# A change to a kernel

A Trainium2 kernel in raw Bass. Each change is traced through the code before it is run; then its result is given, and at the end why.

## The inputs

From the reference program:

~~~python
D_MODEL = 1024
BATCH = 1
SEQ = 2048
DEPTH = 1
D_MIX = D_MODEL
HEAD_DIM = 64
W_A = D_MIX // 4
W_B = D_MIX // 4
W_C = D_MIX - W_A - W_B
N_HEADS_A = W_A // HEAD_DIM
N_Q_HEADS = W_C // HEAD_DIM
GQA_GROUP = 4
N_KV_HEADS = N_Q_HEADS // GQA_GROUP
KV_W = N_KV_HEADS * HEAD_DIM
CHUNK = 128
CONV_WIDTH = 31
CONV_PAD = CONV_WIDTH // 2
WINDOW = 128
BLOCK = 128
N_BUCKETS = 32
MAX_DISTANCE = 128
LN_EPS = 1e-5
NEG_INF = -1e30
DEEPNORM_ALPHA = (2 * DEPTH) ** 0.25
DEEPNORM_BETA = (8 * DEPTH) ** -0.25
SPLITS = (W_A, W_A, W_A,
          W_B, W_B, W_B,
          W_C, KV_W, KV_W, W_C)
D_IN = 3 * W_A + 3 * W_B + 2 * W_C + 2 * KV_W
ATTN_WIDTH = 3 * D_MODEL // 4
N_ATTN_HEADS = ATTN_WIDTH // HEAD_DIM
CONV_WIDTH_2 = D_MODEL - ATTN_WIDTH
MIX_WIDTH = ATTN_WIDTH + CONV_WIDTH_2
IN_WIDTH = 4 * ATTN_WIDTH + 4 * CONV_WIDTH_2
CONV_K = 3
DILATED_PATTERNS = ((128, 1), (512, 4), (2048, 16))
ROPE_THETA = 10000.0
NORM_EPS = 1e-6
_drawn_inputs = setup_inputs
def setup_inputs(seed=0):
    out = dict(first_inputs(seed))
    for name, value in second_inputs(seed + 1).items():
        if name != "x":
            out[name + "_2"] = value
    return out
def setup_inputs(seed=0):
    import zlib
    import numpy as np
    out = dict(_drawn_inputs(seed))
    spreads = {}
    factors = {'gmlp_ln_g': 7.308,
     'gmlp_ln_b': 8.0,
     'b_spatial': 3.601,
     'conv_b': 8.0,
     'conv_ln_g': 6.17,
     'conv_ln_b': 8.0,
     'attn_sink': 64.0,
     'rel_bias': 3.238,
     'norm_pre_g_2': 3.735,
     'norm_post_g_2': 46.444}
    for name, (base, spread) in spreads.items():
        noise = np.random.default_rng([zlib.crc32(name.encode()), seed]).standard_normal(out[name].shape)
        drawn = base * np.exp(spread * noise) if base else spread * noise
        out[name] = __import__('jax').numpy.asarray(drawn.astype(out[name].dtype))
    for name, factor in factors.items():
        out[name] = (out[name] * factor).astype(out[name].dtype)
    return out
~~~

## The kernel

This version passes the check below. Parts that the changes do not touch are left out, as marked.

~~~python
import itertools
import concourse.bass as bass
from concourse import mybir
F32 = mybir.dt.float32
FR = mybir.dt.float32r
FH = mybir.dt.float16
BF = mybir.dt.bfloat16
ALU = mybir.AluOpType
ACT = mybir.ActivationFunctionType
S, D = 2048, 1024
NT = S // 128
NEG = -1e30
# ... lines 13 to 15 left out
PATTERNS = (1, 4, 16)
STRIPES = {1: 16, 4: 4, 16: 1}
PSCALE = 1024.0
VW = 194
PW = 132
# ... lines 21 to 23 left out
    def up(self, by=1):
        self.n += by
        return self.h, by
    def at(self, k):
        return self, (self.base + k if k > 0 else 0)
# ... lines 29 to 32 left out
        self.e, self.seen = e, {}
    def wait_ge(self, sem, value):
        if self.seen.get(sem, 0) < value:
            self.seen[sem] = value
            self.e.wait_ge(sem.h, value)
def two_block_program(nc, A, out, ctx, stack):
    pe, act, dve, pool, sp = (Engine(e) for e in (nc.tensor, nc.scalar, nc.vector, nc.gpsimd, nc.sync))
# ... lines 40 to 43 left out
    def sem(name):
        if name not in named:
            kind = kind_of(name)
            old = spare.get(kind)
            named[name] = old.pop() if old else Sem(ctx.enter_context(nc.semaphore(f"{name}_{next(serial)}")))
            named[name].base = named[name].n
        return named[name]
    def sems(name, n):
        return [sem(f"{name}{i}") for i in range(n)]
# ... lines 53 to 67 left out
    def scratch(name, shape, dt=F32):
        return nc.dram_tensor("scr_" + name, shape, dt, kind="Internal").ap()
    def f(ap):
        return ap.bitcast(F32)
    def sb(name, shape, dt=F32, scope=ctx):
        return scope.enter_context(nc.sbuf_tensor(name, shape, dt))
    def sbs(name, n, shape, dt=F32, scope=ctx):
        return [sb(f"{name}{i}", shape, dt, scope) for i in range(n)]
# ... lines 76 to 101 left out
        for dst, src in ((ident[:], A["c_ident"]), (gT[:], A["ln_in_g"].rearrange("(t p) -> p t", p=128)),
                         (bT[:], A["ln_in_b"].rearrange("(t p) -> p t", p=128))):
            nc.sync.dma_start(dst, src, allow_slow_non_contiguous=True).then_inc(*c_first.up(16))
    def sp_other_constants():
        pairs = [(sink[:], A["attn_sink"].partition_broadcast(128).rearrange("p a h -> p (a h)")),
# ... lines 107 to 112 left out
        for dst, src in pairs:
            nc.sync.dma_start(dst, src, allow_slow_non_contiguous=True).then_inc(*c_rest.up(16))
    nc.gpsimd.memset(power[:], -0.5).then_inc(*g_set.up())
    def products(dst, a, b, n):
        ins = None
        for k in range(n):
            (ah, al), (bh, bl) = a(k), b(k)
            for m, (x, y) in enumerate(((ah, bh), (ah, bl), (al, bh))):
                ins = nc.tensor.matmul(dst, x, y, start=k == 0 and m == 0, stop=k == n - 1 and m == 2)
# ... lines 122 to 166 left out
    def pe_dense(kind, step, g, n, wts, xh, xl, bank):
# ... lines 168 to 171 left out
        if kind == "n":
            i = 2 * g + step
            for u in range(2):
                ss = slice(256 * i + 128 * u, 256 * i + 128 * u + 128)
                ins = products(bank[:, 256 * u:256 * u + 256], lambda k: (xh[:, k, ss], xl[:, k, ss]), lambda k: (wh[:, k, :], wl[:, k, :]), 8)
            return ins
        for u in range(4):
            ss = slice(512 * g + 128 * u, 512 * g + 128 * u + 128)
            ins = products(bank[:, 128 * u:128 * u + 128], lambda k: (xh[:, k, ss], xl[:, k, ss]),
# ... lines 181 to 187 left out
    def norm_stage(tag, scope, src, gain, shift, gain_ready, x_ready, late, xh, xl, keep, wts, outs, heads, ones):
        begin()
        handed_over = hand_over() if late else ()
        x_in, v_out, h_out, l_out = sems("nx", 4), sems("vo", 2), sems("sh", 2), sems("sl", 2)
# ... lines 192 to 199 left out
        vo = sbs(f"{tag}vo", 2, [128, vt, vh, 194 if ones else 192], BF, scope)
        vr = sbs(f"{tag}vr", 2, [128, 512], F32, scope)
# ... lines 202 to 206 left out
        work = [("load", 0)]
# ... lines 208 to 236 left out
        def sp_fetch(g):
            for t in range(4):
# ... lines 239 to 241 left out
                elif t == 0:
                    for token in x_ready:
                        sp.wait_ge(*token)
                nc.sync.dma_start(xs[t][:], src[r:r + 128, :]).then_inc(*x_in[t].up(16))
# ... lines 246 to 279 left out
        def pe_program():
            for item in work:
                if item[0] == "turn":
# ... lines 283 to 285 left out
                    for k in range(8):
                        bank, before = turn_bank[g, k]
                        pe.wait_ge(*before)
                        for t in range(4):
                            ins = nc.tensor.transpose(bank[:, 128 * t:128 * t + 128], xs[t][:, 128 * k:128 * k + 128], ident[:])
                        ins.then_inc(*p_tr.up())
# ... lines 292 to 298 left out
        def act_program():
            take_over(act)
            for item in work:
                if item[0] == "load" and wts.chunks[item[1]]["fast"]:
                    wts.act_hi(item[1])
                elif item[0] == "turn":
                    g = item[1]
                    for k in range(8):
# ... lines 307 to 310 left out
                        bias = {} if shift is None else {"bias": shift[:, k:k + 1]}
                        nc.scalar.activation(xf[m % 2][:], bank[:], ACT.Identity, scale=gain[:, k:k + 1], **bias).then_inc(*a_turn.up())
                        act.wait_ge(*a_turn.now())
                        nc.scalar.activation(xh[:, k, 512 * g:512 * g + 512], xf[m % 2][:], ACT.Copy).then_inc(*a_xh.up())
                elif item[0] == "group":
                    _, n, g = item
                    for kind, step, mm, e, (bank, _) in steps[n, g]:
                        act.wait_ge(*p_mm.at(mm))
                        if kind == "f":
                            act.wait_ge(*h_out[(e - 1) % 2].at(16 * ((e - 1) // 2)))
                            act.wait_ge(*d_kl.at(e - 2))
# ... lines 322 to 328 stand in the diff
        def value_part(o, m):
            at = 64 * m + (2 if ones and m else 0)
# ... lines 331 to 354 left out
                            nc.vector.scalar_tensor_tensor(lbuf[(e - 1) % 2][:], bank[:], wts.chunks[n]["scale"], f(hbuf[(e - 1) % 2][:]),
                                                           ALU.mult, ALU.subtract).then_inc(*d_kl.up())
# ... lines 357 to 377 left out
        def sp_program():
# ... lines 379 to 382 left out
            for item in work:
# ... lines 384 to 389 left out
                elif item[0] == "group":
                    _, n, g = item
                    for kind, step, mm, e, _ in steps[n, g]:
                        i = index_of(kind, step, g)
                        if kind == "f":
                            hi_dst, lo_dst = outs[n](i)
# ... lines 396 to 398 left out
                            nc.sync.dma_start(lo_dst, f(lbuf[(e - 1) % 2][:])).then_inc(*l_out[(e - 1) % 2].up(16))
                        else:
# ... lines 401 to 407 stand in the diff
        act_program()
        pe_program()
    def conv_stage(scope, wts, first, xh, xl):
        begin()
        s_out, br_in, bo_out, cv_out = sems("sf", 3), sems("br", 2), sem("bo0"), sem("cv0")
        b_in = sems("ld", 5)
# ... lines 414 to 416 left out
        fbuf, tbuf = sbs("s1s", 3, [128, 512], F32, scope), sbs("s1st", 2, [128, 512], F32, scope)
        ain, acc = sb("ain", [128, S + 30], scope=scope), sb("acc", [128, S], scope=scope)
        oneh, relb, mrow = sb("oneh", [32, 512], scope=scope), sb("relb", [32, 8], scope=scope), sb("mrow", [8, 512], scope=scope)
        flip, brev, bout = sb("flip", [128, 128], scope=scope), sbs("brev", 2, [128, 384], F32, scope), sb("bout", [128, 384], scope=scope)
        chunks = ("conv", "cg", "bg", "conv", "ug", "ug")
        work, taps, n_bias, n_conv, n_ug = [], [], 0, -1, -1
# ... lines 423 to 446 left out
        for at, item in enumerate(work):
# ... lines 448 to 488 left out
        def act_program():
            for at, item in enumerate(work):
                if item[0] == "conv":
# ... lines 492 to 494 left out
                    cols = slice(15 + 512 * (i % 4), 527 + 512 * (i % 4))
                    if i < 4:
                        act.wait_ge(*d_tap.at(120 * c))
                        nc.scalar.activation(ain[:, cols], p["bank"][:], ACT.Copy, scale=0.5).then_inc(*a_cv.up())
# ... lines 499 to 514 left out
                elif item[0] == "tap" and item[3] == 0:
# ... lines 516 to 520 left out
                    nc.scalar.activation(acc[:, 512 * q:512 * q + 512], ain[:, 512 * q:512 * q + 512], ACT.Identity,
                                         scale=cw[:, c, 0:1], bias=cb[:, c:c + 1]).then_inc(*a_tap.up())
# ... lines 523 to 527 left out
        def dve_program():
            for at, item in enumerate(work):
                if item[0] == "conv":
                    _, c, i = item
                    cols = slice(15 + 512 * (i % 4), 527 + 512 * (i % 4))
# ... lines 533 to 556 left out
                elif item[0] == "tap" and item[3] > 0:
                    _, c, q, m = item
                    cols = slice(512 * q, 512 * q + 512)
# ... lines 560 to 572 left out
        def sp_program():
            for at, item in enumerate(work):
                if item[0] == "load":
                    wts.sp_load(item[1])
                elif item[0] in ("cg", "bg"):
                    p = plan[item]
                    sp.wait_ge(*d_si.at(p["k"]))
                    dst = natural(scg if item[0] == "cg" else sbg, 0, item[2])
# ... lines 581 to 591 left out
                elif item[0] == "bias":
# ... lines 593 to 601 left out
                    if 1 <= item[1] < 9:
# ... lines 603 to 605 left out
                        src = bass.AP(toep.tensor, h * 512, [[1, 128], [1, 384]])
# ... lines 607 to 612 left out
    def spatial_stage(scope, wts, first, xh, xl):
# ... lines 614 to 626 left out
        rows = {n: sb("row" + n, [128, 256], scope=scope) for n in ("ag", "ab", "cg", "cb")}
        work, open_ = [], [["ws", 0, 0]]
# ... lines 629 to 658 left out
        for at, item in enumerate(work):
# ... lines 660 to 868 left out
        bias = sb("bias", [128, 8, 384], scope=scope)
        kT = [sb(f"kT{n}", [128, S], FR, scope) for n in ("A", "B", "l")]
# ... lines 871 to 874 left out
        sm, pr = sbs("sm", 3, [128, 384], F32, scope), sbs("pr", 5, [128, 384], F32, scope)
# ... lines 876 to 878 left out
        q_in, g_in, k_in, b_in, v_in = sems("q", 2), sems("cg", 3), sems("k1", 4), sems("b1", 4), sems("v1", 4)
        p_s, p_pt, p_o = sem("p_s"), sem("p_pt"), sem("p_o")
        a_ph, a_ex, a_sk = sem("a_ph"), sem("a_ex"), sem("a_sk")
# ... lines 882 to 1192 left out
    def rope_stage(scope, wts, first, xh, xl):
# ... lines 1194 to 1200 left out
        for n in range(6):
            dst, r0, scale = ((q2h, q2l), 256 * n, -0.125) if n < 3 else ((k2h, k2l), 256 * (n - 3), 1.0)
# ... lines 1203 to 1273 left out
    def gate_stage(scope, wts, first, xh, xl):
# ... lines 1275 to 1307 left out
        def act_program():
            for x in tiles:
# ... lines 1310 to 1315 left out
                elif what in ("bt", "gate"):
                    act.wait_ge(*p_mm.at(x["mm"]))
                    act.wait_ge(*x["t_before"])
                    nc.scalar.activation(tbuf[x["t"]][:], bank[:], ACT.Tanh, scale=0.5).then_inc(*a_t.up())
# ... lines 1320 to 1324 left out
        def dve_program():
            for x in tiles:
# ... lines 1327 to 1331 left out
                elif what == "hd":
# ... lines 1333 to 1335 left out
                    own = uin[:, 2 + i4:6 + i4, :]
                    nc.vector.tensor_tensor(own, bank[:].rearrange("p (r l) -> p r l", r=4), own, ALU.mult).then_inc(*d_hc.up())
                    if x["i"] == 7:
# ... lines 1339 to 1344 left out
                        nc.vector.tensor_scalar(acc[:], taps[:, 0:S], cw2[:, c, 0:1], None, ALU.mult).then_inc(*d_cv.up())
                        for m in range(1, 3):
                            dve.wait_ge(*d_cv.now())
                            nc.vector.scalar_tensor_tensor(acc[:], taps[:, 128 * m:128 * m + S], cw2[:, c, m:m + 1], acc[:], ALU.mult, ALU.add).then_inc(*d_cv.up())
# ... lines 1349 to 1387 left out
        act_program()
        pe_program()
# ... lines 1390 to 1412 stand in the diff
        units = []
        for n, (j, d) in enumerate(pairs):
            nb = NT // d
# ... lines 1416 to 1420 left out
        for n, u in enumerate(fours):
            for x in units[u:u + 4]:
                x["of4"] = n
        work, later, mixing, n_mix = [], [], [], 0
        mixes, mixed = [], {}
# ... lines 1426 to 1432 stand in the diff
                if part_:
                    list_.append(("mix", entry[0], part_))
                if part_ == "G":
                    mixed[mixes[entry[0]]["j"], mixes[entry[0]]["q"]] = entry[0]
                if not entry[1]:
                    mixing.remove(entry)
        pair_parts, loading = [], []
        work += [("pair", 0, 4, k) for k in range(10)] + [("values", 0)] + [("pair", 0, 4, k) for k in range(10, 40)]
        def step(s):
# ... lines 1442 to 1449 left out
            if 0 <= s - 6 < N:
                work.append(("gather", s - 6))
                x = units[s - 6]
# ... lines 1453 to 1459 stand in the diff
            n, g = s // 16, s % 16
            j, d = pairs[n]
            step(s)
            mix_on(2 if (j, d) == (5, 16) else 4, work)
            if g == 6 and n + 1 < len(pairs):
# ... lines 1465 to 1482 left out
        for n in range(NT):
            if n + 1 < NT:
# ... lines 1485 to 1487 left out
            if n + 2 < NT:
# ... lines 1489 to 1491 left out
            mix_on(2, later)
        later.append(("finish", NT - 1))
# ... lines 1494 to 1500 stand in the diff
        OPS = {"B": 3, "D": 5, "F": 4, "G": 6}
        for item in work + later:
            if item[0] == "scores":
                x = units[item[1]]
                u = item[1]
# ... lines 1506 to 1517 stand in the diff
                x = units[item[1]]
                if x["g"] % 2 == 0:
                    on_act = x["d"] < 16 and x["g"] % 4 == 2
                    n_row[not on_act] += 1
                    o_bank = obk.take(a_row.at(n_row[0]) if on_act else d_row.at(n_row[1]))
# ... lines 1523 to 1529 stand in the diff
                if part_ == "A":
                    m["slot"], m["k"] = len(mix_order) % 2, len(mix_order)
# ... lines 1532 to 1535 left out
                if part_ in OPS:
                    mix_n[m["by"]] += OPS[part_]
                    after[item[1], part_] = (g_mix if m["by"] == "pool" else d_mix).at(mix_n[m["by"]])
                if part_ == "G":
                    y_n[m["by"]][m["slot"]] += 16
                    stored[item[1]] = (yp if m["by"] == "pool" else yo)[m["slot"]].at(y_n[m["by"]][m["slot"]])
        mix_of = {(m["j"], m["q"]): m["t"] for m in mixes}
        def blocks(x, d):
            return x.rearrange("p (r t l) -> p t r l", t=NT, l=8 * d)
        def stripes(x, d):
            return x.rearrange("(r t l) c -> r l t c", t=NT, l=8 * d)
# ... lines 1547 to 1559 stand in the diff
        def mix_views(m):
            c, k = cm[m["slot"]], m["slot"]
            src = [kept[m["j"] % 2][:, 4 * m["q"]:4 * m["q"] + 4, :], c[:, :, 0, :], c[:, :, 1, :]]
            heads = [x[:, :, 0:130].rearrange("p t (h c) -> p t h c", h=2) for x in src]
            return src, heads, ce[k][:, 3], [ce[k][:, n] for n in range(3)], cd[k]
        def mix_ops(eng, e, m, part_, done):
            src, heads, M, E, cdk = mix_views(m)
            t = m["t"]
            if part_ == "B":
                eng.wait_ge(*d_min.at(2 * m["min"]))
                for n in range(3):
                    e.tensor_tensor(E[n], M, src[n][:, :, 130:132], ALU.subtract).then_inc(*done.up())
            elif part_ == "D":
                eng.wait_ge(*a_mix.at(m["min"]))
                for n in range(3):
                    e.tensor_tensor(cdk[:, n], E[n], heads[n][:, :, :, 64], ALU.mult).then_inc(*done.up())
                eng.wait_ge(*done.now())
                e.tensor_tensor(M, cdk[:, 0], cdk[:, 1], ALU.add).then_inc(*done.up())
                eng.wait_ge(*done.now())
                e.tensor_tensor(M, M, cdk[:, 2], ALU.add).then_inc(*done.up())
            elif part_ == "F":
                eng.wait_ge(*d_rec.at(m["min"]))
                e.tensor_scalar(M, M, 0.5, None, ALU.mult).then_inc(*done.up())
                eng.wait_ge(*done.now())
                for n in range(3):
                    e.tensor_tensor(cdk[:, n], E[n], M, ALU.mult).then_inc(*done.up())
            elif part_ == "G":
                eng.wait_ge(*done.now())
                V = [h[:, :, :, 0:64] for h in heads]
                for n in range(3):
                    e.tensor_tensor(V[n], V[n], cdk[:, n].unsqueeze(3).to_broadcast([128, 4, 2, 64]), ALU.mult).then_inc(*done.up())
                eng.wait_ge(*done.now())
                e.tensor_tensor(V[0], V[0], V[1], ALU.add).then_inc(*done.up())
                eng.wait_ge(*done.now())
                e.tensor_tensor(V[0], V[0], V[2], ALU.add).then_inc(*done.up())
                gv = gt[m["slot"]][:].rearrange("p t (h c) -> p t h c", h=2)
                eng.wait_ge(*done.now())
                eng.wait_ge(*g_in[m["slot"]].at(16 * (m["k"] // 2 + 1)))
                e.tensor_tensor(gv, V[0], gv, ALU.mult).then_inc(*done.up())
        def mix_dst(m):
            return y2[512 * m["q"]:512 * m["q"] + 512, 128 * m["j"]:128 * m["j"] + 128].rearrange("(t p) c -> p t c", p=128)
        def pe_unit(item):
            if item[0] == "scores" and item[1] % 2 == 0:
                two = units[item[1]:item[1] + 2]
                x = two[1]
                j, d, buf = x["j"], x["d"], qk[x["j"] % 2]
                if j == 0:
                    for c in range(x["g"] // 4 + 1 if d == 16 else 4):
# ... lines 1608 to 1613 stand in the diff
                    pe.wait_ge(*before)
                for x in two:
                    for second in (False, True):
                        for hh in range(2):
# ... lines 1618 to 1632 stand in the diff
                for hh in range(2):
                    for c in range(x["nk"]):
                        ins = nc.tensor.transpose(bank[:, w * hh + 128 * c:w * hh + 128 * c + 128], p[:, hh, 128 * c:128 * c + 128], ident[:])
                ins.then_inc(*p_pt.up())
            elif item[0] == "gather":
                u, x = item[1], units[item[1]]
                w, nk, vt = x["w"], x["nk"], vr[x["n"] % 2]
# ... lines 1640 to 1646 left out
                for hh in range(2):
                    c0 = 130 * (x["g"] % 2) + 65 * hh
                    for c in range(nk):
                        pc = slice(w * hh + 128 * c, w * hh + 128 * c + 128)
                        for m, (a, v_at, n) in enumerate(((ph, 0, 65), (ph, 66, 64), (ph, 130, 64), (pl, 66, 64), (pl, 0, 65))):
                            vc = slice(VW * hh + v_at, VW * hh + v_at + n)
                            ins = nc.tensor.matmul(bank[:, c0:c0 + n], a[:, pc], vt[:, x["v0"] + c, vc],
                                                   start=c == 0 and m == 0, stop=c == nk - 1 and m == 4)
                ins.then_inc(*p_o.up())
        def act_unit(item):
            if item[0] == "turn":
                u, x = item[1], units[item[1]]
                act.wait_ge(*p_pt.at(u + 1))
                act.wait_ge(*p_o.at(u - 2))
                nc.scalar.activation(pth[u % 3][:, 0:2 * x["w"]], x["t"][0][:, 0:2 * x["w"]], ACT.Copy, scale=PSCALE).then_inc(*a_ph.up())
            elif item[0] == "exps":
# ... lines 1663 to 1671 stand in the diff
                    act.wait_ge(*p_o.at(u + 1))
                    act.wait_ge(*before_row(x))
                    nc.scalar.activation(rows_of(x), x["o"][0][:, 0:260].rearrange("p (g c) -> p g c", g=2), ACT.Copy).then_inc(*a_row.up())
            elif item[0] == "mix" and item[2] == "C":
                m = mixes[item[1]]
                act.wait_ge(*after[item[1], "B"])
                nc.scalar.activation(ce[m["slot"]][:, 0:3], ce[m["slot"]][:, 0:3], ACT.Exp).then_inc(*a_mix.up())
        def dve_unit(item):
            if item[0] == "scores":
# ... lines 1681 to 1691 stand in the diff
                w = 2 * x["w"]
                dve.wait_ge(*a_ph.at(u + 1))
# ... lines 1694 to 1699 left out
                    nc.vector.tensor_copy(rows_of(x), x["o"][0][:, 0:260].rearrange("p (g c) -> p g c", g=2)).then_inc(*d_row.up())
            elif item[0] == "mix":
# ... lines 1702 to 1708 stand in the diff
                    if m["k"] >= 2:
                        dve.wait_ge(*after[mix_order[m["k"] - 2], "G"])
                    nc.vector.tensor_tensor(M, src[0][:, :, 130:132], src[1][:, :, 130:132], ALU.min).then_inc(*d_min.up())
                    dve.wait_ge(*d_min.now())
                    nc.vector.tensor_tensor(M, M, src[2][:, :, 130:132], ALU.min).then_inc(*d_min.up())
# ... lines 1714 to 1716 left out
                if m["by"] == "dve" and part_ in OPS:
                    mix_ops(dve, nc.vector, m, part_, d_mix)
# ... lines 1719 to 1724 stand in the diff
                    pool.wait_ge(*p_s.at(fours[n - 3] + 4))
                for token in [q.at(160) for q in q0_in] if j == 0 else [qk_in[j % 2].at(160 * ((j + 1) // 2))]:
                    pool.wait_ge(*token)
                nc.gpsimd.tensor_copy(qd[n % 3][hh][:].rearrange("p t (r l) -> p t r l", l=8 * d), blocks(qk[j % 2][hh][:], d)[:, g:g + 4]).then_inc(*g_q.up())
            elif item[0] == "mix":
                m = mixes[item[1]]
                if m["by"] == "pool" and item[2] in OPS:
                    mix_ops(pool, nc.gpsimd, m, item[2], g_mix)
                    if item[2] == "G":
                        pool.wait_ge(*after[item[1], "G"])
                        nc.gpsimd.dma_start(mix_dst(m), gt[m["slot"]][:]).then_inc(*yp[m["slot"]].up(16))
        def sp_unit(item):
            if item[0] == "pair":
                _, j, parts, k = item
                c, hh, part_ = k // 10, k % 10 // 5, k % 5
                cols = slice(S // parts * c, S // parts * c + S // parts)
                done = q0_in[c] if parts > 1 else qk_in[j % 2]
                rows, own, buf = slice(128 * j + 64 * hh, 128 * j + 64 * hh + 64), slice(64 * hh, 64 * hh + 64), qk[j % 2]
                half = slice(64 * (part_ // 2), 64 * (part_ // 2) + 64)
# ... lines 1744 to 1750 stand in the diff
                    nc.sync.dma_start(f(buf[2 + hh][half, cols]), k2h[rows, cols]).then_inc(*done.up(16))
            elif item[0] == "values":
                n = item[1]
                j, d = pairs[n]
# ... lines 1755 to 1783 stand in the diff
            elif item[0] == "mix" and item[2] == "G" and mixes[item[1]]["by"] == "dve":
# ... lines 1785 to 1798 stand in the diff
        wait_all(hand_over([g_mix, *yp, *cm_in, *g_in]))
        scope.__exit__(None, None, None)
        with stack() as sc:
            wp.hi, wp.lo = (sb("wp" + n, [128, 8, D], FR, sc) for n in "hl")
            yn = sbs("yn", 3, [128, 768], F32, sc)
            yt = [[sb(f"y2t{n}{i}", [128, 8, 128], FR, sc) for n in "hl"] for i in range(3)]
            pg = sb("pg2", [128, D], scope=sc)
            xr, ybuf = sbs("x2r", 3, [128, D], F32, sc), sbs("yo", 3, [128, D], F32, sc)
            sq, ss = sb("sq", [128, 512], scope=sc), sb("ss", [128, 3, 4], scope=sc)
            pg_in, n_in, t_in, x_in, o2_out = sem("ld1"), sems("yn", 3), sems("y2", 3), sems("xr", 3), sems("out", 3)
# ... lines 1809 to 1817 left out
            def pe_out(item):
                if item[0] == "turn_out":
                    n = item[1]
                    for h, (k0, k) in enumerate(((0, 4), (4, 2))):
# ... lines 1822 to 1824 left out
                        for c in range(k):
                            ins = nc.tensor.transpose(bank[:, 128 * c:128 * c + 128], yn[n % 3][:, 128 * (k0 + c):128 * (k0 + c) + 128], ident[:])
                        ins.then_inc(*p_tr.up())
                elif item[0] == "project":
# ... lines 1829 to 1832 left out
                    for h in range(2):
                        bank, before = m_bank[n, h]
                        pe.wait_ge(*before)
                        pe.wait_ge(*wp.done(1 if h == 0 else 3))
                        cs = slice(512 * h, 512 * h + 512)
                        products(bank[:], lambda c: (yh[:, c, :], yl[:, c, :]), lambda c: (wp.hi[:, c, cs], wp.lo[:, c, cs]), 8).then_inc(*p_mm.up())
            def act_out(item):
                if item[0] == "split":
                    c = item[1]
                    act.wait_ge(*wp.landed(c))
                    nc.scalar.activation(wp.hi[:, :, wp.cols(c)], wp.raw[c % 2][:], ACT.Copy).then_inc(*a_wp.up())
                elif item[0] == "turn_out":
                    n = item[1]
                    for h, (k0, k) in enumerate(((0, 4), (4, 2))):
                        act.wait_ge(*p_tr.at(2 * n + h + 1))
                        act.wait_ge(*p_mm.at(2 * (n - 2)))
                        nc.scalar.activation(yt[n % 3][0][:, k0:k0 + k, :], t_bank[n, h][0][:, 0:128 * k].rearrange("p (k s) -> p k s", k=k), ACT.Copy).then_inc(*a_yh.up())
# ... lines 1850 to 1856 left out
            def dve_out(item):
                if item[0] == "split":
                    c = item[1]
                    dve.wait_ge(*a_wp.at(c + 1))
                    nc.vector.tensor_tensor(wp.lo[:, :, wp.cols(c)], wp.raw[c % 2][:], f(wp.hi[:, :, wp.cols(c)]), ALU.subtract).then_inc(*d_wp.up())
                elif item[0] == "turn_out":
                    n = item[1]
                    for h, (k0, k) in enumerate(((0, 4), (4, 2))):
                        dve.wait_ge(*a_yh.at(2 * n + h + 1))
                        nc.vector.tensor_tensor(yt[n % 3][1][:, k0:k0 + k, :], t_bank[n, h][0][:, 0:128 * k].rearrange("p (k s) -> p k s", k=k),
                                                f(yt[n % 3][0][:, k0:k0 + k, :]), ALU.subtract).then_inc(*d_yl.up())
# ... lines 1868 to 1895 left out
            def sp_out(item):
                if item[0] == "fetch":
                    n = item[1]
                    rows = slice(128 * n, 128 * n + 128)
# ... lines 1900 to 1902 left out
                    nc.sync.dma_start(yn[n % 3][:], y2[rows, :]).then_inc(*n_in[n % 3].up(16))
                    sp.wait_ge(*p_mm.at(2 * (n - 2)))
                    for dst, src in zip(yt[n % 3], (c2h, c2l)):
                        nc.sync.dma_start(f(dst[:, 6:8, :]), src[:, rows].rearrange("(c p) s -> p c s", p=128)).then_inc(*t_in[n % 3].up(16))
                    sp.wait_ge(*g_y2.at(n - 2))
                    nc.sync.dma_start(xr[n % 3][:], x1[rows, :]).then_inc(*x_in[n % 3].up(16))
# ... lines 1909 to 1914 left out
            nc.sync.dma_start(pg[:], A["norm_post_g_2"].partition_broadcast(128)).then_inc(*pg_in.up(16))
# ... lines 1916 to 1930 left out
    x = A["x"][0]
    ug = scratch("ug", [S, 256])
    yab = scratch("yab", [S, 512])
    sbg, scg = scratch("sbg", [S, 256]), scratch("scg", [S, 512])
    ycv = scratch("ycv", [256, S])
    qh, ql = scratch("qh", [512, S]), scratch("ql", [512, S])
    kh, kl = scratch("kh", [128, S]), scratch("kl", [128, S])
    v3 = scratch("v3", [S, 2 * 192], BF)
    x1 = scratch("x1", [S, D])
# ... lines 1940 to 1946 stand in the diff
    y2 = scratch("y2", [S, 768])
    def chunk(kind, cols, fast=False, scale=1.0):
        return dict(kind=kind, cols=cols, fast=fast, scale=scale)
# ... lines 1950 to 1955 left out
               chunk("n", [(AV, 256)]), chunk("n", [(CG + 256, 256)])]
    def keys_or_values(i):
# ... lines 1958 to 1964 stand in the diff
            return qh[r:r + 128, c:c + 512], ql[r:r + 128, c:c + 512]
        return dst
    with stack() as sc:
        xh, xl = sb("xh", [128, 8, S], FR, sc), sb("xl", [128, 8, S], FR, sc)
        wts = Weights("w1", sc, A["w_in"][0], chunks1)
# ... lines 1970 to 1978 left out
    with stack() as s1:
        Y = sb("Y", [128, NT, 512], scope=s1)
        wo_hi, wo_lo = (sb("wo" + n, [128, 8, D], FR, s1) for n in "hl")
# ... lines 1982 to 1988 left out
    chunks2 += [chunk("f", [(at + 256 * c, 256)]) for at in (Q2, K2) for c in range(3)]
    chunks2 += [chunk("f", [(H2, 128), (C2, 128)]), chunk("f", [(B2, 128), (GC2, 128)]), chunk("n", [(G2, 256)]),
# ... lines 1991 to 1997 stand in the diff
        with stack() as s2:
            norm_stage("b", s2, x1, g2T, None, REST, x1_done, True, xh, xl, False, wts, [values(c) for c in range(3)], (2, 4), True)
# ... lines 2000 to 2045 left out
~~~

## The check

Each version is built for the chip and then run in the instruction-level simulator with its race detector on. The run must end, and the outputs must be finite and agree with the reference within bounds. A version can fail by a data race, a semaphore race, a deadlock, NaN or inf, wrong values, a read of memory that it has not written, or a refusal by the build. The simulator fills memory that was never written with NaN and refuses most reads of bytes that still belong to an earlier tile.

## Change 1, to the kernel above

~~~diff
--- before.py
+++ after.py
@@ -322,7 +322,7 @@
                             nc.scalar.activation(hbuf[(e - 1) % 2][:], bank[:], ACT.Copy, scale=wts.chunks[n]["scale"]).then_inc(*a_kh.up())
                         else:
                             o, r = vo[(e - 1) % 2], vr[(e - 1) % 2]
-                            act.wait_ge(*v_out[(e - 1) % 2].at(16 * ((e - 1) // 2)))
+                            act.wait_ge(*v_out[(e - 1) % 2].at((48 if ones else 16) * ((e - 1) // 2)))
                             nc.scalar.activation(value_part(o, 0), value_view(bank), ACT.Copy).then_inc(*a_v.up())
                             act.wait_ge(*d_v.at(2 * e - 1))
                             nc.scalar.activation(value_part(o, 1), value_view(r), ACT.Copy).then_inc(*a_v.up())
@@ -401,7 +401,9 @@
                             sp.wait_ge(*d_v.at(2 * e))
                             if ones:
                                 sp.wait_ge(*g_one.at(2))
-                            nc.sync.dma_start(outs[n](i), vo[(e - 1) % 2][:].rearrange("p t h c -> p t (h c)")).then_inc(*v_out[(e - 1) % 2].up(16))
+                            src = vo[(e - 1) % 2][:].rearrange("p t h c -> p t (h c)")
+                            for m, dst in enumerate(outs[n](i)):
+                                nc.sync.dma_start(dst, src if m == 0 else src[:, m - 1, :]).then_inc(*v_out[(e - 1) % 2].up(16))
         sp_program()
         pool_program()
         dve_program()
@@ -1390,23 +1392,23 @@
     def dilated_stage(late_scope, out_dst):
         begin()
         kept = sbs("kept", 2, [128, NT, PW], F32, late_scope)
-        part_rows = sbs("prow", 2, [128, NT, PW], F32, late_scope)
         cm, gt = sbs("cm", 2, [128, 4, 2, PW], F32, late_scope), sbs("gt", 2, [128, 4, 128], F32, late_scope)
         ce, cd = sbs("ce", 2, [128, 4, 4, 2], F32, late_scope), sbs("cd", 2, [128, 4, 4, 2], F32, late_scope)
         wp = OutWeights("wp", late_scope, A["w_out_2"], 256, 2, None, None)
         scope = stack().__enter__()
-        qk = [[sb(f"qk{n}{i}", [128, S], FR, scope) for n in ("qA", "qB", "kA", "kB", "l")] for i in range(2)]
+        qk = [[sb(f"qk{n}{i}", [128, S], FR, scope) for n in ("qA", "qB", "kA", "kB", "lA", "lB")] for i in range(2)]
         qd = [sbs(f"qd{i}", 2, [128, 4, 128], FR, scope) for i in range(3)]
+        ob = sbs("ob", 4, [128, 4, PW], F32, scope)
         vr = sbs("v2", 2, [128, 16, 2 * VW], BF, scope)
-        sm, pr = sbs("s2m", 3, [128, 2, 256], F32, scope), sbs("p2r", 4, [128, 2, 256], F32, scope)
+        pr = sbs("p2r", 6, [128, 2, 256], F32, scope)
         pth, ptl = sbs("p2h", 3, [128, 512], FH, scope), sbs("p2l", 3, [128, 512], FH, scope)
-        mask = {d: sb(f"mask{d}", [128, 256], scope=scope) for d in PATTERNS}
-        m_in, qk_in, q0_in, v_in, o_out = sem("ld0"), sems("qk", 2), sems("qk0", 4), sems("v2", 2), sems("ob", 2)
+        mask = {d: sb(f"mask{d}", [128, 128 if d == 16 else 256], scope=scope) for d in PATTERNS}
+        m_in, qk_in, q0_in, v_in, o_out = sem("ld0"), sems("qk", 2), sems("qk0", 4), sems("v2", 2), sems("ob", 4)
         cm_in, g_in, yp, yo = sems("cm", 2), sems("gt", 2), sems("yp", 2), sems("yo", 2)
         p_s, p_pt, p_o = sem("p_s"), sem("p_pt"), sem("p_o")
         a_ph, a_ex, a_row, a_mix = sem("a_ph"), sem("a_ex"), sem("a_row"), sem("a_mix")
         d_mx, d_pl, d_row, d_min, d_rec, d_mix, d_mask = (sem("d_" + n) for n in ("mx", "pl", "row", "min", "rec", "mix", "mask"))
-        g_q, g_mix = sem("g_q"), sem("g_mix")
+        g_zero, g_q, g_mix = sem("g_zero"), sem("g_q"), sem("g_mix")
         ORDER = PATTERNS[::-1]
         pairs = [(j, d) for j in range(6) for d in (ORDER if j < 5 else ORDER[::-1])]
         N = 16 * len(pairs)
@@ -1426,7 +1428,7 @@
         def mix(j, quarter, final, delay, by, list_):
             t = len(mixes)
             mixes.append(dict(j=j, q=quarter, final=final, by=by, t=t))
-            mixing.append([t, [None] * delay + ["A"] + [None] * (3 if j < 5 else 0) + list("BCDEFG")])
+            mixing.append([t, [None] * delay + ["A"] + [None] * (10 if j < 5 else 0) + list("BCDEFG")])
         def mix_on(most, list_):
             for entry in mixing[:most]:
                 part_ = entry[1].pop(0)
@@ -1453,7 +1455,7 @@
                 j, d, g = x["j"], x["d"], x["g"]
                 if g == 15 and d == 1 and j < 5:
                     for quarter in range(4):
-                        mix(j, quarter, quarter == 3, 9 * quarter, "pool", work)
+                        mix(j, quarter, quarter == 3, 2 + 8 * quarter, "pool", work)
                 if j == 5 and d == 16 and g % 4 == 3:
                     mix(j, g // 4, False, 0, "pool" if g == 3 else "dve", work)
         for s in range(N):
@@ -1494,7 +1496,6 @@
         tbk, obk = Banks([4, 5]), Banks([6, 7])
         s_before = bank_free[0:4]
         bank_free[0:4] = [d_mx.at(2 * N)] * 4
-        ob_n, ob_free, parts_at = [0, 0], [], {}
         n_ob, n_row, row_at, o_bank, values_at, v_n = 0, [0, 0], {}, None, {}, [0, 0]
         after, mix_n, stored, y_n = {}, {"pool": 0, "dve": 0}, {}, {"pool": [0, 0], "dve": [0, 0]}
         mix_order, min_n, act_n = {}, 0, 0
@@ -1506,12 +1507,8 @@
                 x["s"] = [banks[u // 2 % 2 * 2 + hh][:, 256 * (u % 2):256 * (u % 2) + x["w"]] for hh in range(2)]
                 x["s_before"] = s_before if u < 4 else [d_mx.at(2 * (u - 4) + 4)]
                 if x["d"] < 16:
-                    n_ob += x["g"] == 0
+                    n_ob += x["g"] % 4 == 0
                     x["ob"] = n_ob - 1
-                    if x["g"] == 0:
-                        ob_free.append(o_out[x["ob"] % 2].at(ob_n[x["ob"] % 2]))
-                        ob_n[x["ob"] % 2] += 16 * STRIPES[x["d"]]
-                        parts_at.setdefault(x["j"], []).append(o_out[x["ob"] % 2].at(ob_n[x["ob"] % 2]))
             elif item[0] == "turn":
                 units[item[1]]["t"] = tbk.take(d_pl.at(item[1] + 1))
             elif item[0] == "gather":
@@ -1523,7 +1520,7 @@
                 x["o"], x["row_by"], x["rows"] = o_bank, on_act, (a_row.at(n_row[0]), d_row.at(n_row[1]))
             elif item[0] == "values":
                 n = item[1]
-                v_n[n % 2] += 16 * STRIPES[pairs[n][1]]
+                v_n[n % 2] += 64 if pairs[n][1] == 4 else 16
                 values_at[n] = v_in[n % 2].at(v_n[n % 2])
             elif item[0] == "mix":
                 m, part_ = mixes[item[1]], item[2]
@@ -1547,13 +1544,12 @@
         def before_row(x):
             if x["d"] == 16:
                 return after[mix_of[x["j"] - 2, 3], "G"] if x["j"] >= 2 else d_mx.at(0)
-            return ob_free[x["ob"]]
-        def out_of(x):
-            return kept[x["j"] % 2] if x["d"] == 16 else part_rows[x["ob"] % 2]
+            return o_out[x["ob"] % 4].at(16 * (x["ob"] // 4))
         def row_of(x):
-            return out_of(x)[:, x["g"], :]
+            return kept[x["j"] % 2][:, x["g"], :] if x["d"] == 16 else ob[x["ob"] % 4][:, x["g"] % 4, :]
         def rows_of(x):
-            return out_of(x)[:, x["g"] - 1:x["g"] + 1, 0:130]
+            g = x["g"]
+            return kept[x["j"] % 2][:, g - 1:g + 1, 0:130] if x["d"] == 16 else ob[x["ob"] % 4][:, g % 4 - 1:g % 4 + 1, 0:130]
         def own_rows(m):
             n = next(n for n, p in enumerate(pairs) if p == (m["j"], 16))
             return 16 * n + (15 if m["j"] < 5 else 4 * m["q"] + 3)
@@ -1608,6 +1604,7 @@
                         pe.wait_ge(*q0_in[c].at(160))
                 else:
                     pe.wait_ge(*qk_in[j % 2].at(160 * ((j + 1) // 2)))
+                pe.wait_ge(*g_zero.at(4))
                 if d < 16:
                     pe.wait_ge(*g_q.at(2 * (x["of4"] + 1)))
                 for before in two[0]["s_before"]:
@@ -1618,15 +1615,12 @@
                             g, k0 = x["g"], x["g"] - x["nk"] + 1
                             dst = x["s"][hh].rearrange("p (t r l) -> p t r l", t=x["nk"], l=8 * d)
                             q = buf[hh][:, 128 * g:128 * g + 128] if d == 16 else qd[x["of4"] % 3][hh][:, g % 4, :]
-                            own = slice(64 * hh, 64 * hh + 64)
-                            if second:
-                                ins = nc.tensor.matmul(dst, q[own], blocks(buf[4][:], d)[own, k0:g + 1], start=False, stop=True)
-                            else:
-                                nc.tensor.matmul(dst, q, blocks(buf[2 + hh][:], d)[:, k0:g + 1], start=True, stop=False)
+                            keys = buf[(4 if second else 2) + hh]
+                            ins = nc.tensor.matmul(dst, q, blocks(keys[:], d)[:, k0:g + 1], start=not second, stop=second)
                 ins.then_inc(*p_s.up(2))
             elif item[0] == "turn":
                 u, x = item[1], units[item[1]]
-                w, p = x["w"], pr[u % 4]
+                w, p = x["w"], pr[u % 6]
                 bank, before = x["t"]
                 pe.wait_ge(*before)
                 pe.wait_ge(*a_ex.at(2 * u + 2))
@@ -1663,9 +1657,8 @@
                 u, x = item[1], units[item[1]]
                 w, row = x["w"], row_of(x)
                 act.wait_ge(*d_mx.at(2 * u + 2))
-                act.wait_ge(*p_pt.at(u - 3))
                 for hh in range(2):
-                    nc.scalar.activation(pr[u % 4][:, hh, 0:w], sm[u % 3][:, hh, 0:w], ACT.Exp, bias=row[:, 130 + hh:131 + hh], scale=-1.0).then_inc(*a_ex.up())
+                    nc.scalar.activation(pr[u % 6][:, hh, 0:w], pr[u % 6][:, hh, 0:w], ACT.Exp, bias=row[:, 130 + hh:131 + hh], scale=-1.0).then_inc(*a_ex.up())
             elif item[0] == "gather":
                 u, x = item[1], units[item[1]]
                 if x["g"] % 2 == 1 and x["row_by"]:
@@ -1681,11 +1674,11 @@
                 u, x = item[1], units[item[1]]
                 w, row = x["w"], row_of(x)
                 dve.wait_ge(*p_s.at(u + 1))
-                dve.wait_ge(*a_ex.at(2 * (u - 2)))
+                dve.wait_ge(*p_pt.at(u - 5))
                 dve.wait_ge(*before_row(x))
                 dve.wait_ge(*d_mask.at(2))
                 for hh in range(2):
-                    nc.vector.tensor_tensor_reduce(sm[u % 3][:, hh, 0:w], x["s"][hh], mask[x["d"]][:, 256 - w:256], 1.0, -NEG,
+                    nc.vector.tensor_tensor_reduce(pr[u % 6][:, hh, 0:w], x["s"][hh], mask[x["d"]][:, (128 if x["d"] == 16 else 256) - w:], 1.0, -NEG,
                                                    ALU.add, ALU.min, row[:, 130 + hh:131 + hh]).then_inc(*d_mx.up())
             elif item[0] == "rest":
                 u, x = item[1], units[item[1]]
@@ -1702,7 +1695,7 @@
                 m, part_ = mixes[item[1]], item[2]
                 src, _, M, _, _ = mix_views(m)
                 if part_ == "B":
-                    dve.wait_ge(*cm_in[m["slot"]].at(32 * (m["k"] // 2 + 1)))
+                    dve.wait_ge(*cm_in[m["slot"]].at(128 * (m["k"] // 2 + 1)))
                     for token in units[own_rows(m)]["rows"]:
                         dve.wait_ge(*token)
                     dve.wait_ge(*d_mx.at(2 * own_rows(m) + 2))
@@ -1719,6 +1712,7 @@
         def pool_unit(item):
             if item[0] == "reorder":
                 _, u, hh = item
+                pool.wait_ge(*g_zero.at(4))
                 x = units[u]
                 j, d, g, n = x["j"], x["d"], x["g"], x["of4"]
                 if n >= 3:
@@ -1744,7 +1738,7 @@
                 if j >= 2:
                     sp.wait_ge(*p_s.at(48 * (j - 1)))
                 if part_ == 4:
-                    nc.sync.dma_start(f(buf[4][own, cols]), k2l[rows, cols]).then_inc(*done.up(16))
+                    nc.sync.dma_start(f(buf[4 + hh][own, cols]), k2l[rows, cols]).then_inc(*done.up(16))
                 elif part_ % 2 == 0:
                     nc.sync.dma_start(f(buf[hh][half, cols]), (q2h, q2l)[hh ^ (part_ // 2)][rows, cols]).then_inc(*done.up(16))
                 else:
@@ -1755,29 +1749,35 @@
                 c = 2 * VW * j
                 if n >= 2:
                     sp.wait_ge(*p_o.at(16 * (n - 1)))
-                for r in range(STRIPES[d]):
-                    nc.sync.dma_start(vr[n % 2][8 * d * r:8 * d * r + 8 * d, :, :], stripes(v23[:, c:c + 2 * VW], d)[r]).then_inc(*v_in[n % 2].up(16))
+                if d == 1:
+                    nc.sync.dma_start(vr[n % 2][:], v21[:, c:c + 2 * VW].rearrange("(t p) c -> p t c", p=128)).then_inc(*v_in[n % 2].up(16))
+                else:
+                    for r in range(STRIPES[d]):
+                        nc.sync.dma_start(vr[n % 2][8 * d * r:8 * d * r + 8 * d, :, :], stripes(v23[:, c:c + 2 * VW], d)[r]).then_inc(*v_in[n % 2].up(16))
             elif item[0] == "weights":
                 wp.sp_load(item[1])
             elif item[0] == "gather":
                 u, x = item[1], units[item[1]]
                 j, d, g = x["j"], x["d"], x["g"]
-                if g == 15 and d < 16:
+                if g % 4 == 3 and d < 16:
                     for token in x["rows"]:
                         sp.wait_ge(*token)
                     sp.wait_ge(*d_mx.at(2 * u + 2))
-                    for r in range(STRIPES[d]):
-                        nc.sync.dma_start(stripes(part[d][j], d)[r], out_of(x)[8 * d * r:8 * d * r + 8 * d, :, :]).then_inc(*o_out[x["ob"] % 2].up(16))
+                    dst = part[d][j][128 * (g - 3):128 * (g + 1), :].rearrange("(t p) c -> p t c", p=128)
+                    nc.sync.dma_start(dst, ob[x["ob"] % 4][:]).then_inc(*o_out[x["ob"] % 4].up(16))
             elif item[0] == "mix" and item[2] == "A":
                 m = mixes[item[1]]
                 j, q, k, slot = m["j"], m["q"], m["k"], m["slot"]
                 rows = slice(512 * q, 512 * q + 512)
-                for token in parts_at[j]:
-                    sp.wait_ge(*token)
+                for i in range(4):
+                    sp.wait_ge(*o_out[i].at(16 * (2 * j + 2)))
                 if k >= 2:
                     sp.wait_ge(*after[mix_order[k - 2], "G"])
                 for n, d in enumerate((4, 1)):
-                    nc.sync.dma_start(cm[slot][:, :, n, :], part[d][j][rows, :].rearrange("(t p) c -> p t c", p=128)).then_inc(*cm_in[slot].up(16))
+                    for i in range(4):
+                        t = 4 * q + i
+                        src = part[d][j].rearrange("(r b s l) c -> r s b l c", r=d, b=NT // d, s=STRIPES[d])[t % d, t // d]
+                        nc.sync.dma_start(cm[slot][:, i, n, :], src).then_inc(*cm_in[slot].up(16))
                 if k >= 2:
                     sp.wait_ge(*stored[mix_order[k - 2]])
                 nc.sync.dma_start(gt[slot][:], sg2[rows, 128 * j:128 * j + 128].rearrange("(t p) c -> p t c", p=128)).then_inc(*g_in[slot].up(16))
@@ -1785,14 +1785,17 @@
                 m = mixes[item[1]]
                 sp.wait_ge(*after[item[1], "G"])
                 nc.sync.dma_start(mix_dst(m), gt[m["slot"]][:]).then_inc(*yo[m["slot"]].up(16))
-        nc.sync.dma_start(mask[16][:], A["c_mask2"]).then_inc(*m_in.up(16))
+        for buf in qk:
+            for hh in range(2):
+                nc.gpsimd.memset(f(buf[4 + hh][64 - 64 * hh:128 - 64 * hh, :]), 0.0).then_inc(*g_zero.up())
+        nc.sync.dma_start(mask[16][:], A["c_mask2"][:, 128:256]).then_inc(*m_in.up(16))
         for d in (4, 1):
             for r in range(STRIPES[d]):
-                nc.sync.dma_start(sm[d // 4][8 * d * r:8 * d * r + 8 * d, 0, :], A["c_mask2"].rearrange("(l r) k -> r l k", r=STRIPES[d])[r]).then_inc(*m_in.up(16))
+                nc.sync.dma_start(pr[d // 4][8 * d * r:8 * d * r + 8 * d, 0, :], A["c_mask2"].rearrange("(l r) k -> r l k", r=STRIPES[d])[r]).then_inc(*m_in.up(16))
         dve.wait_ge(*m_in.at(16 * 21))
         for d in (4, 1):
             nc.vector.tensor_copy(mask[d][:].rearrange("p (t r l) -> p t r l", t=2, l=8 * d),
-                                  sm[d // 4][:, 0, :].rearrange("p (t l r) -> p t r l", t=2, l=8 * d)).then_inc(*d_mask.up())
+                                  pr[d // 4][:, 0, :].rearrange("p (t l r) -> p t r l", t=2, l=8 * d)).then_inc(*d_mask.up())
         for program in (sp_unit, pool_unit, dve_unit, act_unit, pe_unit):
             for item in work:
                 program(item)
@@ -1940,7 +1943,7 @@
     toep, biasd = scratch("toep", [8, 512]), scratch("biasd", [128, 8, 384])
     q2h, q2l = scratch("q2h", [768, S]), scratch("q2l", [768, S])
     k2h, k2l = scratch("k2h", [768, S]), scratch("k2l", [768, S])
-    v23 = scratch("v23", [S, 12 * VW], BF)
+    v23, v21 = scratch("v23", [S, 12 * VW], BF), scratch("v21", [S, 12 * VW], BF)
     sg2 = scratch("sg2", [S, 768])
     c2h, c2l = scratch("c2h", [256, S]), scratch("c2l", [256, S])
     part = {d: [scratch(f"part{d}_{j}", [S, PW]) for j in range(6)] for d in (4, 1)}
@@ -1958,7 +1961,7 @@
         if i < 4:
             cols = slice(512 * i, 512 * i + 512)
             return kh[:, cols], kl[:, cols]
-        return v3[512 * (i - 4):512 * (i - 4) + 512, :].rearrange("(u p) c -> p u c", p=128)
+        return [v3[512 * (i - 4):512 * (i - 4) + 512, :].rearrange("(u p) c -> p u c", p=128)]
     def queries(p0):
         def dst(i):
             r, c = 128 * (p0 + i // 4), 512 * (i % 4)
@@ -1991,7 +1994,9 @@
                 chunk("f", [(H2 + 128, 128), (C2 + 128, 128)]), chunk("f", [(B2 + 128, 128), (GC2 + 128, 128)]),
                 chunk("n", [(G2 + 256, 256)]), chunk("n", [(G2 + 512, 256)])]
     def values(c):
-        return lambda i: v23[256 * i:256 * i + 256, 4 * VW * c:4 * VW * c + 4 * VW].rearrange("(u p) c -> p u c", p=128)
+        cols = slice(4 * VW * c, 4 * VW * c + 4 * VW)
+        return lambda i: [v23[256 * i:256 * i + 256, cols].rearrange("(u p) c -> p u c", p=128),
+                          *(v21[:, cols].rearrange("(b r l) c -> r b l c", r=16, l=8)[2 * i + u] for u in range(2))]
     with stack() as sc:
         xh, xl = sb("xh2", [128, 8, S], FR, sc), sb("xl2", [128, 8, S], FR, sc)
         wts = Weights("w2", sc, A["w_in_2"], chunks2)
~~~

### Trace

1. Hunks in order.
- norm_stage ACT: the `v_out` wait becomes 48 per use when `ones`.
- norm_stage SP: stores loop over `outs[n](i)`.
- dilated_stage buffers: `part_rows` and `sm` go; `lA`/`lB` and `ob` (4 tiles) come; `pr` goes from four to six; `mask[16]` is 128 wide; semaphores `ob0..3` and `g_zero` are added.
- Mixes: delay `2 + 8 * quarter`, ten Nones before B.
- Plan: `ob` counted per four units; `v_n` 64 or 16.
- `before_row`, `row_of`, `rows_of` use `ob`.
- PE: `g_zero` wait, full-height second product, `pr[u % 6]`.
- ACT: Exp in place, `p_pt` wait removed. DVE: `p_pt.at(u - 5)` replaces the `a_ex` wait; `cm_in` counts 128.
- Pool: `g_zero` wait and four memsets.
- SP: k2l to `buf[4 + hh]`, `v21` loads, block-order `part` stores, eight small `cm` loads.
- Mask staging in `pr`; DRAM `v21`; `keys_or_values` and `values` return lists.

2. Value stores. With `ones`, `values(c)` returns one `v23` view and two `v21` views: three DMAs, 48 per use of a slot. The ACT wait is `48 * ((e - 1) // 2)`: e=1,2 give 0, e=3 gives 48, e=5 gives 96. Without `ones`, `keys_or_values` returns a list of one, so 16. Slot use k+1 is issued only after the refill, which waits for all of use k, so increments of two uses never mix.

3. Is `v21` in the order that `vr` needs for d=1? Storage row is rho*128+m. The old load put stripe r, offset l at partition 8r+l, block t, with m=8t+l. `v21` viewed as "(b r l) c -> r b l c" at index 2i+u stores rho=2i+u, m=8b+l to row 128b+8rho+l. For rho=0, m=9 that is row 129; for rho=15, m=127 it is row 2047. The load "(t p) c -> p t c" returns block b, partition 8rho+l. The order agrees. Counts: d=16 one DMA, d=4 four, d=1 one, matching `64 if pairs[n][1] == 4 else 16`.

4. Are these DMA shapes legal? The source `src[:, m - 1, :]` is [128, 776] and the destination [16, 8, 776]. The `cm` load is [128, 132] from [4, 32, 132] or [16, 8, 132]. Element counts and traversal order match. The SBUF side as written steps partitions only in dim 0, which is what the Trainium skill's DMA page asks of the SBUF side. The Trainium skill does not say whether the builder wants equal shapes; this remains a residual build risk.

5. Low keys. For hh=0 q has q2h on partitions 0:64 and q2l on 64:128; hh=1 is mirrored by `(q2h, q2l)[hh ^ (part_ // 2)]`. k2l lands on `own`, and the memset zeroes `64 - 64 * hh:128 - 64 * hh`, meaning 64:128 for hh=0 and 0:64 for hh=1. The full-height product therefore equals q2h·k2l as before. Memset and DMA touch disjoint partitions. Two sets of two give `g_zero` 4; PE waits `g_zero.at(4)`. Ten DMAs per pair half remain, so 160 holds.

6. Could the memsets hit memory that an earlier stage still uses? Pool issues them with no printed wait ahead of them. The mask DMA on SP also starts with no printed wait. `begin()`, `wait_all` and the calling lines are left out, so whether Pool has waited cannot be read. Nothing printed shows a conflict.

7. `pr` ring. DVE unit u writes `pr[u % 6]`; its previous reader is the PE transpose of unit u-6, which makes `p_pt` u-5. That is the wait. At u=5 it is 0; at u=6 it is 1; at u=287 it is 282. Exp waits `d_mx.at(2 * u + 2)` and rewrites in place; PE waits `a_ex.at(2 * u + 2)`. Unit u-6's Exp is finished because its transpose waited for it. The removed ACT wait protected a separate output tile; the same reuse is now guarded one engine earlier. The `a_ex` wait removed from DVE guarded `sm`, which no longer exists. Could it lock? Gather is at lag 6 and needs its turn first, so turn u-6 is listed no later than step u. The exact turn lag is left out, but the old Exp wait on turn u-4 already bounds it.

8. Staging in `pr[1]` and `pr[0]`: 1+4+16=21 DMAs, and `m_in.at(16 * 21)` waits for all. DVE copies, then scores wait `d_mask.at(2)` before overwriting. `mask[16]` holds columns 128:256; w=128 gives slice 0:128, the same values as before. d=4 and d=1 keep `256 - w`.

9. `ob` ring. `n_ob` rises at g=0,4,8,12 for d<16: eight per j. Tile `ob % 4` waits `16 * (ob // 4)`: ob=0..3 wait 0, ob=4 waits 16, ob=47 waits 176. One 16-count store per use, issued at g%4==3 after both row tokens and `d_mx.at(2 * u + 2)`. `rows_of` at g=5 fills 0:2, at g=7 fills 2:4, columns 0:130; the min fills 130:132. All 132 columns are written before the store. Store k+1 of a tile follows the wait for store k, so no count mixes.

10. `part` order. The store puts block g, partition p at row 128g+p. The load for t=4q+i (rho=t) takes residue `t % d`, stripe `t // d`, b and l. d=4, rho=6: residue 2, stripe 1, row 512*2+128b+32+l, m=32b+l. From `blocks`, storage 6*128+m = 512*1+(256+m), so block (256+m)//32 = 8+b and partition 32+l: row 128(8+b)+32+l. Equal. d=1, rho=15: row 128b+120+l, also equal. The load waits each `o_out[i].at(16 * (2 * j + 2))`; eight tiles per j over four slots gives exactly two uses. j=5 waits 192, reached since d=1 and d=4 run first there.

11. `cm_in`: two patterns times four is eight DMAs, 128 per slot use, matched by `128 * (m["k"] // 2 + 1)`. Reuse waits for G of k-2.

12. Mix schedule. Entry q has A at index 2+8q, B at 13+8q, G at 18+8q. A(q+2) is also at 18+8q, but entry q is popped first, so G(q) is listed before it. Last G for j<5 is index 42, below 48. For j=4 (creation at step 245) q=3 ends at 287. In (5,16) only two entries advance: at 272 these are q=2 and q=3, q=2 leaves at 279, and j=5's first arrives at 281, running A..G to 287. Its k=20 waits for k=18, done at 279; k=21 starts after 287. B order keeps A order. No cycle appears.

13. Space in bytes: `kept` 16896, `cm` 8448, `gt` 4096, `ce`+`cd` 512, raw `wp` taken as two of 8192: 16384, `qk` 98304, `qd` 12288, `ob` 8448, `vr` 24832, `pr` 12288, `pth`/`ptl` 6144, masks 2560. Sum 211200; `ident` adds 512: 211712. The usable space is about 208 KiB, about 212,800, leaving about 1,100. The printed constants (gains, conv taps of 2x31 floats, sink, power) take a few hundred bytes. It fits narrowly, with part of the constants unseen.

14. Weighing. Layouts, counts and ring distances all agree. Remaining risks are a shape check or the narrow space at the build, then unseen ordering of Pool's memsets. The riskiest new access is DVE's write to `pr[u % 6]`, closed by `dve.wait_ge(*p_pt.at(u - 5))`. The version is expected to pass.

Verdict before the run: it passes the check (chance of passing: 75 in 100).

### Result

The version passed the check. It also gave the right result on a Trainium2 chip.

## Why change 1 passed

A near version failed with a data race:

~~~text
RaceCondition: Serialization hazard (Pool instruction with Q7 core 0 writing SBUF partitions 64-79 then Pool instruction with Q7 core 4 writing SBUF partitions 64-79): the earlier instruction is Pool instruction #221 and engine Pool is only synchronized with Pool instructions through #218 when the current instruction issues; two Q7 cores both reading, or both writing, the same 16 SBUF partitions at the same time can corrupt data and hang the Pool engine (seen on trn2 hardware). Make the Pool engine wait for the earlier instruction's completion before it issues the current one.
Earlier instruction:
[cut]
~~~

From that version to this one:

~~~diff
--- before.py
+++ after.py
@@ -1713,4 +1713,5 @@
             if item[0] == "reorder":
                 _, u, hh = item
+                pool.wait_ge(*g_zero.at(4))
                 x = units[u]
                 j, d, g, n = x["j"], x["d"], x["g"], x["of4"]
~~~

The easiest place to break is on Pool itself. The new memsets start at partition 64 for `hh = 0`, so Q7 core 0 writes partitions 64-79. A `reorder` copy into `qd[n % 3][hh][:]` starts at partition 0 and covers 128 partitions, so core 4 writes 64-79.

The buffers differ, but the rule, stated by the message, forbids two cores reading or both writing the same 16 partitions at once. The Trainium skill's GPSIMD page adds that consecutive Pool instructions are no barrier between cores.

The line that keeps it right is `pool.wait_ge(*g_zero.at(4))` in `reorder`: four memsets each give one increment. The near version lacks only that line. Its message names core 0, then core 4, both writing 64-79, with #221 unwaited. Likely #221 is a memset starting at 64 and the second instruction a first `reorder` copy; the printed part does not name them.

The other waits do not serve there. The `q0_in` tokens count SP's DMAs, `p_s` is waited only from `n >= 3`, and `g_zero` on PE holds PE alone. The memsets among themselves start at 64 or 0 and are 64 partitions high, so a 16-partition group always meets the same core.

The trace in hindsight. The forecast was right, but the trace did not test the place the near version shows. Step 1 lists the Pool `g_zero` wait. Step 5 then uses `g_zero` only for PE, and step 14 names `pr[u % 6]` as the riskiest access. Its layout, count and ring checks are sound. No verdict of a step is false here, but some details are. Step 5 counts ten DMAs per pair half: `sp_unit` issues ten per pair (for pair 0, ten per column quarter), five for each `hh`, and 160 still holds. Step 1 says that `ob0..3` are added, while `ob0` and `ob1` were there before. Step 13 took the size of `wp.raw` as a guess, and steps 6 and 7 rested on left-out lines. The result settles the build doubts of steps 4 and 13, and in the simulator the ordering doubt of step 6.

To carry over. When a change adds Pool instructions that start at another partition than their Pool neighbours, map each one's cores from its own start partition, and look for a Pool wait wherever two different cores would access the same 16 partitions, even in different buffers.
